# A change to a kernel

A Trainium2 kernel in Tile. Each change is traced through the code before it is run; then its result is given, and at the end why.

## The inputs

From the reference program:

~~~python
D_MODEL = 2048
BATCH = 1
SEQ = 256
DEPTH = 1
GDN_HEADS = 16
GDN_HEAD_K = 128
GDN_HEAD_V = 128
GDN_CONV = 4
GDN_CHUNK = 64
QK_W = GDN_HEADS * GDN_HEAD_K
V_W = GDN_HEADS * GDN_HEAD_V
SC_WIDTH = 2048
SC_CONV = 3
D_FF = -(-8 * D_MODEL // (3 * 256)) * 256
EPS = 1e-6
IN_SIZES = (QK_W, QK_W, V_W, V_W, GDN_HEADS, GDN_HEADS, SC_WIDTH, SC_WIDTH, SC_WIDTH, D_MODEL, D_MODEL)
IN_WIDTH = sum(IN_SIZES)
kernel_name = "hybrid_gdn_shortconv_gated_merge"
_drawn_inputs = setup_inputs
def setup_inputs(seed: int = 0) -> dict:
    key = jax.random.key(seed)
    ks = jax.random.split(key, 17)
    L = DEPTH
    nrm = lambda k, shape, fan_in: jax.random.normal(k, shape, jnp.float32) * (fan_in ** -0.5)
    gain = lambda k, shape: 1.0 + 0.02 * jax.random.normal(k, shape, jnp.float32)
    return {
        "x": jax.random.normal(ks[0], (BATCH, SEQ, D_MODEL), jnp.float32),
        "ln_mix_g": gain(ks[1], (L, D_MODEL)),
        "w_in": nrm(ks[2], (L, D_MODEL, IN_WIDTH), D_MODEL),
        "conv_qkv_w": nrm(ks[3], (L, GDN_CONV, 2 * QK_W + V_W), GDN_CONV),
        "A_log": jnp.log(jax.random.uniform(ks[4], (L, GDN_HEADS), jnp.float32, 1.0, 16.0)),
        "dt_bias": 0.1 * jax.random.normal(ks[5], (L, GDN_HEADS), jnp.float32),
        "gdn_norm_g": gain(ks[6], (L, GDN_HEAD_V)),
        "w_proj_a": nrm(ks[7], (L, V_W, D_MODEL), V_W),
        "conv_sc_w": nrm(ks[8], (L, SC_CONV, SC_WIDTH), SC_CONV),
        "w_proj_b": nrm(ks[9], (L, SC_WIDTH, D_MODEL), SC_WIDTH),
        "w_out": nrm(ks[10], (L, D_MODEL, D_MODEL), D_MODEL),
        "ln_ffn_g": gain(ks[11], (L, D_MODEL)),
        "w_gate": nrm(ks[12], (L, D_MODEL, D_FF), D_MODEL),
        "w_up": nrm(ks[13], (L, D_MODEL, D_FF), D_MODEL),
        "w_down": nrm(ks[14], (L, D_FF, D_MODEL), D_FF),
        "ln_final_g": gain(ks[15], (D_MODEL,)),
    }
def setup_inputs(seed=0):
    import zlib
    import numpy as np
    out = dict(_drawn_inputs(seed))
    spreads = {}
    factors = {'dt_bias': 8.0, 'gdn_norm_g': 8.0, 'ln_ffn_g': 4.446, 'ln_final_g': 2.748}
    for name, (base, spread) in spreads.items():
        noise = np.random.default_rng([zlib.crc32(name.encode()), seed]).standard_normal(out[name].shape)
        drawn = base * np.exp(spread * noise) if base else spread * noise
        out[name] = __import__('jax').numpy.asarray(drawn.astype(out[name].dtype))
    for name, factor in factors.items():
        out[name] = (out[name] * factor).astype(out[name].dtype)
    return out
~~~

## The kernel

This version passes the check below. Parts that the changes do not touch are left out, as marked.

~~~python
import math
from contextlib import ExitStack
import concourse.bass as bass
import concourse.tile as tile
from concourse import mybir
from concourse.masks import make_identity
from concourse._compat import with_exitstack
F32 = mybir.dt.float32
F32R = mybir.dt.float32r
AF = mybir.ActivationFunctionType
ALU = mybir.AluOpType
P = 128
T = 256
D = 2048
KD = D // P
H = 16
HG = 4
NG = H // HG
DFF = 5632
KF = DFF // P
W = 512
EPS = 1e-6
KGRP = 2
AHEAD = 2
# ... lines 25 to 30 stand in the diff
    tc: tile.TileContext,
    x: bass.AP,
    xT: bass.AP,
    w_in: bass.AP,
    w_ba: bass.AP,
    w_pa: bass.AP,
    w_pb: bass.AP,
    w_out: bass.AP,
    w_gate: bass.AP,
    w_up: bass.AP,
    w_down: bass.AP,
    ln_mix: bass.AP,
    ln_ffn: bass.AP,
    ln_fin: bass.AP,
    cqkv: bass.AP,
    csc: bass.AP,
    a_log: bass.AP,
    dt_bias: bass.AP,
    norm_g: bass.AP,
# ... lines 50 to 55 stand in the diff
    SC0 = 4 * NG
    GT0 = SC0 + 3 * NS
    ctx.enter_context(
        tc.manual_schedule(engines={ENG.PE, ENG.Activation, ENG.DVE, ENG.Pool, ENG.SP})
    )
    const = ctx.enter_context(tc.tile_pool(name="const", bufs=1))
    wpool = ctx.enter_context(tc.tile_pool(name="wpool", bufs=2))
    apool = ctx.enter_context(tc.tile_pool(name="apool", bufs=1))
    io = ctx.enter_context(tc.tile_pool(name="io", bufs=2))
    small = ctx.enter_context(tc.tile_pool(name="small", bufs=2))
# ... lines 66 to 69 left out
    def bank(nm):
        return ps_sm.tile([P, 512], F32, tag="sm", name=nm)
    def pair(pool, tag, nm):
        return tuple(
            pool.tile([P, HG, T], F32R, tag=f"{tag}{e}", name=f"{nm}{e}") for e in "hl"
        )
    order = []
    for g in range(NG):
        order += [(w_in[4 * g + i], KD) for i in range(4)]
    order += [(w_in[SC0 + i], KD) for i in range(3 * NS)]
    for br, wp in enumerate((w_pb, w_pa)):
        for n in range(NS):
            order += [(w_in[GT0 + br * NS + n], KD), (wp[n], KD)]
    order += [(w_out[n], KD) for n in range(NS)]
    for n in range(NF):
# ... lines 85 to 91 stand in the diff
            n = nxt[0]
            src, k0 = groups[n]
            raw = wpool.tile([P, KGRP, W], F32, tag="raw", name=f"raw{n}", bufs=4)
# ... lines 95 to 126 stand in the diff
                for m in range(2):
# ... lines 128 to 138 stand in the diff
    nc.sync.dma_start(g_mix, ln_mix)
    ident = const.tile([P, P], F32, name="ident")
    make_identity(nc, ident)
    ones = const.tile([P, P], F32, name="ones")
    nc.gpsimd.memset(ones, 1.0)
    upper = const.tile([P, P], F32, name="upper")
    lower = const.tile([P, P], F32, name="lower")
    nc.gpsimd.affine_select(
# ... lines 147 to 149 left out
    nc.gpsimd.affine_select(
        out=lower, in_=ones, pattern=[[-1, P]], compare_op=ALU.is_gt, fill=0.0,
# ... lines 152 to 155 left out
    def block_rows(dst, src, e, lo, hi):
        nb = P // e
        nc.gpsimd.affine_select(
            out=dst, in_=src, pattern=[[-e, nb], [0, e]], compare_op=ALU.is_ge,
            fill=0.0, base=-lo, channel_multiplier=1,
        )
        nc.gpsimd.affine_select(
            out=dst, in_=dst, pattern=[[e, nb], [0, e]], compare_op=ALU.is_gt,
            fill=0.0, base=hi, channel_multiplier=-1,
        )
    block_rows(
        dmask.rearrange("p (m e) -> p m e", e=BS), ones.rearrange("p (m e) -> p m e", e=BS), BS, 0, BS
# ... lines 168 to 176 left out
    nc.vector.tensor_reduce(
        out=par[:, 1:2], in_=lmask[:, 0, :], op=ALU.add, axis=mybir.AxisListType.X
    )
    nc.vector.tensor_scalar(
        out=par[:, 0:1], in0=par[:, 1:2], scalar1=-1.0 / BS, scalar2=None, op0=ALU.mult
    )
    nc.vector.tensor_scalar(
        out=par[:, 1:2], in0=par[:, 0:1], scalar1=-1.0, scalar2=-1.0, op0=ALU.mult, op1=ALU.add
    )
    lower_r = const.tile([P, P], F32R, name="lower_r")
    nc.vector.tensor_copy(lower_r, lower)
    ones_r = const.tile([P, P], F32R, name="ones_r")
    nc.vector.tensor_copy(ones_r, ones)
    g_ffn = const.tile([P, KD], F32, name="g_ffn")
    wc = const.tile([P, 3 * H, 4], F32, name="wc")
    wsc = const.tile([P, KD, 3], F32, name="wsc")
    alog = const.tile([P, H], F32, name="alog")
    dtb = const.tile([P, H], F32, name="dtb")
# ... lines 195 to 218 stand in the diff
    def rows_tile(nm):
        return io.tile([P, 2, W], F32, tag="rows", name=nm)
    def chan_tile(nm):
        return io.tile([P, HG, T], F32, tag="cv", name=nm)
# ... lines 223 to 243 stand in the diff
    xg = [pair(apool, f"a{n}", f"xg{n}") for n in range(NS)]
    oa = [pair(apool, f"s{n}", f"oa{n}") for n in range(NS)]
    ob = [pair(apool, f"s{NS + n}", f"ob{n}") for n in range(2)]
    pg = ExitStack()
    gp = pg.enter_context(tc.tile_pool(name="gp", bufs=1))
    wba = gp.tile([P, KD, 2 * H], F32, tag="R", name="wba")
    pba = ps_tc.tile([P, 512], F32, tag="tc", name="pba")
    pbv = [
# ... lines 252 to 281 stand in the diff
    gdec_r = const.tile([P, 2, 2, H], F32R, name="gdec_r")
    aj = const.tile([P, H], F32, name="aj")
    def scalars():
        for m in range(2):
            xm = gp.tile([P, D], F32, tag=("kq", "ua")[m], name=f"xm{m}")
            nc.sync.dma_start(xm, x[:, m, :])
            if m == 0:
# ... lines 289 to 331 stand in the diff
        if qk == 0:
            st["kq", g] = gp.tile([P, HG, 2, T], F32, tag="kq", name=f"kq_{g}")
            st["ss", g] = small.tile([P, 2, 2, HG], F32, tag="ss", name=f"ss_{g}")
        kq, ss = st["kq", g], st["ss", g]
        rows = rows_tile(f"rows_{nm}")
        evac_rows(pt, rows)
# ... lines 338 to 375 stand in the diff
    def post_v(g, pt):
        nm = f"v{g}"
        rows = rows_tile(f"rows_{nm}")
# ... lines 379 to 430 stand in the diff
                )
# ... lines 432 to 467 stand in the diff
                )
            yield
        NM = 2 * HG
        NB = P // BS
        ud = ua[:, :, 0, 0:3:2, :]
# ... lines 473 to 523 stand in the diff
            )
        yield
        M = gp.tile(shp, F32, tag="M", name=f"M_{g}")
        Z = gp.tile(shp, F32, tag="Z", name=f"Z_{g}")
        def each(nm, f, done):
            for cp in range(2):
                b = bank(f"{nm}_{g}_{cp}")
                bv = b.rearrange("p (c i n) -> p c i n", c=2, i=2)
                for c in range(2):
                    for i in range(2):
                        f(bv[:, c, i, :], 2 * cp + c, i)
# ... lines 535 to 554 stand in the diff
            yield
        v = st["v", g]
        u = gp.tile([P, 2, HG, P], F32, tag="M", name=f"u_{g}")
        w = gp.tile([P, HG, P], F32, tag="c32", name=f"w_{g}")
        def quad(nm, f):
            b = bank(nm)
            bv = b.rearrange("p (c n) -> p c n", n=P)
            for c in range(HG):
                f(bv[:, c, :], c)
# ... lines 564 to 584 stand in the diff
        zs = st["z", g]
        ssq = small.tile([P, 2, HG], F32, tag="so", name=f"so_{g}")
        ov = gp.tile([P, 2, HG, P], F32, tag="Z", name=f"ov_{g}")
# ... lines 588 to 633 stand in the diff
        evac_rows(pc, rows)
        yield
        ph_ = None
        while ("h", n) not in st:
# ... lines 638 to 644 stand in the diff
        yield
        y = chan_tile(f"sy{n}")
        st["y", n] = y
        for hp in range(2):
            ch = to_channels(rows, f"sc{n}", hp)
            for j in range(2):
                c = 2 * hp + j
                conv(ch[:, j, :], lambda i: wsc[:, HG * n + c, i:i + 1], 3, y[:, c, :])
            yield
    def post_b(n, pt):
        rows = rows_tile(f"scb{n}")
        evac_rows(pt, rows)
        yield
        y = st["y", n]
        for hp in range(2):
# ... lines 660 to 666 stand in the diff
    for n in range(NS):
        if n == 2:
            drain(last)
# ... lines 670 to 676 stand in the diff
        st["h", n] = product(xg, KD, f"sch{n}")
        pt = product(xg, KD, f"scb{n}")
        lastb = spawn(post_b(n, pt))
    mg = [
        lp.tile([P, 2, W], F32, tag=f"s{2 * NS + n // 2}{'hl'[n % 2]}", name=f"mg{n}") for n in range(NS)
    ]
    mm_ = []
    def post_m(n):
        yield
        hi, lo = mm_[n]
        for hp in range(2):
            ch = to_channels(mg[n], f"m{n}", hp)
            sl = slice(2 * hp, 2 * hp + 2)
            split(hi[:, sl, :], lo[:, sl, :], ch)
            yield
    for br, src in enumerate((ob, oa)):
        for n in range(NS):
            pt = product(xg, KD, f"gate{br}{n}")
            sg = rows_tile(f"sg_{br}_{n}")
            evac_rows(pt, sg, AF.Sigmoid)
            if br == 0 and n == 0:
                drain(lastb)
# ... lines 699 to 708 stand in the diff
    hg = [pair(apool, f"a{n}", f"hg{n}") for n in range(NS)]
    ssh = const.tile([P, 2, NS], F32, name="ssh")
    rh = const.tile([P, 2], F32, name="rh")
    def post_h(n):
# ... lines 713 to 719 stand in the diff
            for j in range(2):
                c = 2 * hp + j
                split(
                    hg[n][0][:, c, :], hg[n][1][:, c, :], ch[:, j, :],
                    scale=g_ffn[:, HG * n + c:HG * n + c + 1],
                )
# ... lines 726 to 739 stand in the diff
        yield
        hi, lo = ff[n]
        for hp in range(2):
            ch = to_channels(sg, f"ff{n}", hp)
            sl = slice(2 * hp, 2 * hp + 2)
            split(hi[:, sl, :], lo[:, sl, :], ch)
            yield
    for n in range(NF):
        pt = product(hg, KD, f"fg{n}")
        if n == 0:
# ... lines 750 to 759 stand in the diff
        ff.append(pair(apool if n < NS + 2 else lp, f"s{n}", f"ff{n}"))
# ... lines 761 to 791 stand in the diff
    KT = w.shape[0] // P
    return np.ascontiguousarray(
        np.stack([w[:, c:c + W].reshape(KT, P, W).transpose(1, 0, 2) for c in cols])
    )
def kernel(**inputs):
    import numpy as np
    import concourse.bacc as _bacc
    from concourse.bass_utils import run_bass_kernel_spmd as _run
# ... lines 800 to 802 left out
    q0, k0, v0, z0, ba0 = 0, D, 2 * D, 3 * D, 4 * D
    b0 = ba0 + 2 * H
    c0, h0, ga0, gb0 = b0 + D, b0 + 2 * D, b0 + 3 * D, b0 + 4 * D
    cols = []
    for g in range(NG):
        cols += [k0 + g * W, q0 + g * W, v0 + g * W, z0 + g * W]
    for n in range(D // W):
        cols += [c0 + n * W, h0 + n * W, b0 + n * W]
    for n in range(D // W):
        cols.append(gb0 + n * W)
    for n in range(D // W):
        cols.append(ga0 + n * W)
    dc = [n * W for n in range(D // W)]
    fc = [n * W for n in range(DFF // W)]
    arrays_l = [
        ("x", np.ascontiguousarray(x.reshape(2, P, D).transpose(1, 0, 2))),
        ("xT", np.ascontiguousarray(x.T.reshape(KD, P, T).transpose(1, 0, 2))),
        ("w_in", _chunks(w_in, cols)),
        ("w_ba", np.ascontiguousarray(w_in[:, ba0:ba0 + 2 * H].reshape(KD, P, 2 * H).transpose(1, 0, 2))),
# ... lines 822 to 827 left out
        ("ln_mix", np.ascontiguousarray(a["ln_mix_g"][0].reshape(KD, P).T)),
        ("ln_ffn", np.ascontiguousarray(a["ln_ffn_g"][0].reshape(KD, P).T)),
        ("ln_fin", np.ascontiguousarray(np.broadcast_to(a["ln_final_g"], (P, D)))),
# ... lines 831 to 838 left out
    for name, arr in arrays_l:
        arrays[f"in_{name}_dram"] = arr
        args.append(
            nc.dram_tensor(f"in_{name}_dram", arr.shape, mybir.dt.from_np(arr.dtype), kind="ExternalInput").ap()
        )
    args.append(nc.dram_tensor("out_0_dram", (P, 2, D), F32, kind="ExternalOutput").ap())
# ... lines 845 to 849 left out
~~~

## The check

Each version is built for the chip and then run in the instruction-level simulator with its race detector on. The run must end, and the outputs must be finite and agree with the reference within bounds. A version can fail by a data race, a semaphore race, a deadlock, NaN or inf, wrong values, a read of memory that it has not written, or a refusal by the build. The simulator fills memory that was never written with NaN and refuses most reads of bytes that still belong to an earlier tile. Tile gives a tile its slot at its first write; tiles of one tag take their slots in the order in which the code first writes them, while other ready work may be reordered; a deadlock over slots is found when the kernel is built.

## Change 1, to the kernel above

~~~diff
--- before.py
+++ after.py
@@ -25,6 +25,39 @@
 BS = 16
 LEVELS = (16, 32, 64)
 ENG = mybir.EngineType
+class Pace:
+    RATE = {"act": (200.0, 0.84), "dve": (70.0, 1.04), "pool": (100.0, 2.3)}
+    def __init__(self):
+        self.t = {"pe": 0.0, "act": 0.0, "dve": 0.0, "pool": 0.0}
+        self.chain = None
+    def spend(self, eng, ns):
+        start = self.t[eng] if self.chain is None else max(self.t[eng], self.chain)
+        self.t[eng] = start + ns
+        if self.chain is not None:
+            self.chain = self.t[eng]
+class Lane:
+    def __init__(self, pace, eng, key):
+        self.pace, self.eng, self.key = pace, eng, key
+    def __getattr__(self, name):
+        f = getattr(self.eng, name)
+        def call(*a, **k):
+            out = k["out"] if "out" in k else a[0]
+            n = math.prod(out.shape[1:])
+            if name == "dma_start":
+                if self.pace.chain is not None:
+                    self.pace.chain += 2800.0
+            elif self.key == "pe":
+                one = name == "transpose"
+                rhs = None if one else (k["rhs"] if "rhs" in k else a[2])
+                cyc = 2 * n if one else n if rhs.dtype == F32R else 4 * n
+                self.pace.spend("pe", max(60, cyc) / 2.4 + 3.0)
+            else:
+                if name == "tensor_reduce":
+                    n = math.prod((k["in_"] if "in_" in k else a[1]).shape[1:])
+                fixed, rate = Pace.RATE[self.key]
+                self.pace.spend(self.key, fixed + rate * n)
+            return f(*a, **k)
+        return call
 @with_exitstack
 def tile_gdn_shortconv_layer(
     ctx: ExitStack,
@@ -50,6 +83,11 @@
     out: bass.AP,
 ):
     nc = tc.nc
+    pace = Pace()
+    pe = Lane(pace, nc.tensor, "pe")
+    act = Lane(pace, nc.scalar, "act")
+    dve = Lane(pace, nc.vector, "dve")
+    pool = Lane(pace, nc.gpsimd, "pool")
     PS = bass.MemoryType.PSUM
     NS = D // W
     NF = DFF // W
@@ -85,7 +123,7 @@
         order += [(w_gate[n], KD), (w_up[n], KD)]
     order += [(w_down[n], KF) for n in range(NS)]
     groups = [(src, k0) for src, KT in order for k0 in range(0, KT, KGRP)]
-    ready = {}
+    ready, freed = {}, {}
     nxt = [0, 0]
     def ensure(i):
         while nxt[0] <= min(i, len(groups) - 1):
@@ -95,32 +133,39 @@
             nc.sync.dma_start(raw, src[:, k0:k0 + KGRP, :])
             wh = wpool.tile([P, KGRP, W], F32R, tag="wh", name=f"wh{n}", bufs=AHEAD + 1)
             wl = wpool.tile([P, KGRP, W], F32R, tag="wl", name=f"wl{n}", bufs=AHEAD + 1)
-            nc.scalar.copy(wh, raw)
-            nc.vector.tensor_tensor(wl, raw, wh, op=ALU.subtract)
-            ready[n] = (wh, wl)
+            chain, pace.chain = pace.chain, freed.get(n - AHEAD - 1, 0.0)
+            act.copy(wh, raw)
+            dve.tensor_tensor(wl, raw, wh, op=ALU.subtract)
+            ready[n] = (wh, wl, pace.chain)
+            pace.chain = chain
             nxt[0] += 1
     tasks = []
-    def step():
+    def step(force=False):
         for t in list(tasks):
+            if not force and t[1] > pace.t["pe"]:
+                continue
+            pace.chain = t[1]
             try:
-                next(t)
+                next(t[0])
+                t[1] = pace.chain
             except StopIteration:
                 tasks.remove(t)
+            pace.chain = None
     def drain(t):
         while t in tasks:
-            step()
-    def spawn(t):
+            step(True)
+    def spawn(gen):
+        t = [gen, pace.t["pe"]]
         tasks.append(t)
         return t
-    def product(stat, KT, nm, before=None):
+    def product(stat, KT, nm, after=None):
         pt = [ps_mm.tile([P, W], F32, tag="mm", name=f"mm{m}_{nm}") for m in range(2)]
         for k0 in range(0, KT, KGRP):
-            if before is not None:
-                before(k0)
             i = nxt[1]
             nxt[1] += 1
             ensure(i)
-            wh, wl = ready.pop(i)
+            wh, wl, at = ready.pop(i)
+            pace.t["pe"] = max(pace.t["pe"], at)
             for j in range(KGRP):
                 k = k0 + j
                 hi, lo = stat[k // HG]
@@ -128,11 +173,14 @@
                     sl = slice(m * P, (m + 1) * P)
                     trio = ((hi, wh), (lo, wh), (hi, wl))
                     for e, (a, w) in enumerate(trio):
-                        nc.tensor.matmul(
+                        pe.matmul(
                             pt[m], a[:, k % HG, sl], w[:, j, :],
                             start=(k == 0 and e == 0), stop=(k == KT - 1 and e == 2),
                         )
-            ensure(i + AHEAD + (before is None))
+            freed[i] = pace.t["pe"]
+            if after is not None:
+                after(k0 // KGRP)
+            ensure(i + AHEAD + 1)
             step()
         return pt
     g_mix = const.tile([P, KD], F32, name="g_mix")
@@ -195,24 +243,24 @@
     ng = const.tile([P, P], F32, name="ng")
     def split(hi, lo, src, scale=None):
         if scale is None:
-            nc.scalar.copy(hi, src)
-            nc.vector.tensor_tensor(lo, src, hi, op=ALU.subtract)
+            act.copy(hi, src)
+            dve.tensor_tensor(lo, src, hi, op=ALU.subtract)
         else:
-            nc.scalar.activation(hi, src, AF.Copy, scale=scale)
-            nc.vector.scalar_tensor_tensor(
+            act.activation(hi, src, AF.Copy, scale=scale)
+            dve.scalar_tensor_tensor(
                 out=lo, in0=src, scalar=scale, in1=hi, op0=ALU.mult, op1=ALU.subtract
             )
     def rsqrt(v, n, nm, scale):
         t = small.tile([P, n], F32, tag=f"rs_t{n}", name=f"rst_{nm}")
-        nc.vector.tensor_scalar(out=t, in0=v, scalar1=scale, scalar2=EPS, op0=ALU.mult, op1=ALU.add)
+        dve.tensor_scalar(out=t, in0=v, scalar1=scale, scalar2=EPS, op0=ALU.mult, op1=ALU.add)
         y = small.tile([P, n], F32, tag=f"rs_y{n}", name=f"rsy_{nm}")
-        nc.scalar.activation(y, t, AF.Ln)
-        nc.scalar.activation(y, y, AF.Exp, scale=-0.5)
+        act.activation(y, t, AF.Ln)
+        act.activation(y, y, AF.Exp, scale=-0.5)
         u = small.tile([P, n], F32, tag=f"rs_u{n}", name=f"rsu_{nm}")
-        nc.vector.tensor_tensor(u, y, y, op=ALU.mult)
-        nc.vector.tensor_tensor(u, u, t, op=ALU.mult)
-        nc.vector.tensor_scalar(out=u, in0=u, scalar1=-0.5, scalar2=1.5, op0=ALU.mult, op1=ALU.add)
-        nc.vector.tensor_tensor(y, y, u, op=ALU.mult)
+        dve.tensor_tensor(u, y, y, op=ALU.mult)
+        dve.tensor_tensor(u, u, t, op=ALU.mult)
+        dve.tensor_scalar(out=u, in0=u, scalar1=-0.5, scalar2=1.5, op0=ALU.mult, op1=ALU.add)
+        dve.tensor_tensor(y, y, u, op=ALU.mult)
         return y, t
     def bc(ap, n):
         return ap.unsqueeze(2).broadcast_to([P, ap.shape[1], n])
@@ -223,21 +271,21 @@
     rx = const.tile([P, 2], F32, name="rx")
     def evac_rows(pt, dst, func=AF.Copy):
         for m in range(2):
-            nc.scalar.activation(dst[:, m, :], pt[m], func, scale=rx[:, m:m + 1])
+            act.activation(dst[:, m, :], pt[m], func, scale=rx[:, m:m + 1])
     def to_channels(rows, nm, hp):
         b = ps_tc.tile([P, 512], F32, tag="tc", name=f"tc_{nm}_{hp}")
         bv = b.rearrange("p (h t) -> p h t", t=T)
         for j in range(2):
             c = 2 * hp + j
             for m in range(2):
-                nc.tensor.transpose(
+                pe.transpose(
                     bv[:, j, m * P:(m + 1) * P], rows[:, m, c * P:(c + 1) * P], ident
                 )
         return bv
     def conv(src, wt, taps, y):
-        nc.vector.tensor_scalar(out=y, in0=src, scalar1=wt(taps - 1), scalar2=None, op0=ALU.mult)
+        act.activation(y, src, AF.Copy, scale=wt(taps - 1))
         for s in range(1, taps):
-            nc.vector.scalar_tensor_tensor(
+            dve.scalar_tensor_tensor(
                 out=y[:, s:], in0=src[:, :T - s], scalar=wt(taps - 1 - s), in1=y[:, s:],
                 op0=ALU.mult, op1=ALU.add,
             )
@@ -252,30 +300,34 @@
         pba[:, 0:2 * H],
         ps_tc.tile([P, 512], F32, tag="tc", name="pbb")[:, 0:2 * H],
     ]
-    def load_x(k0):
-        if k0 % HG:
+    xqs = []
+    def load_x(n):
+        xt = io.tile([P, HG, T], F32, tag="rows", name=f"xt{n}")
+        nc.sync.dma_start(xt, xT[:, n * HG:n * HG + HG, :])
+        xq = chan_tile(f"xq{n}")
+        xqs.append(xq)
+        hi, lo = xg[n]
+        dve.tensor_tensor(xq, xt, bc(g_mix[:, n * HG:n * HG + HG], T), op=ALU.mult)
+        dve.tensor_copy(hi, xq)
+        dve.tensor_tensor(lo, xq, hi, op=ALU.subtract)
+    def after_first(i):
+        if i % 2 == 0:
             return
-        n = k0 // HG
-        xt = io.tile([P, HG, T], F32, tag="rows", name=f"xt{n}")
-        nc.sync.dma_start(xt, xT[:, k0:k0 + HG, :])
-        if n == 0:
-            ensure(0)
-            nc.sync.dma_start(wba, w_ba)
-        xq = chan_tile(f"xq{n}")
-        hi, lo = xg[n]
+        n = i // 2
         for j in range(HG):
-            k = k0 + j
-            nc.vector.tensor_scalar(
-                out=xq[:, j, :], in0=xt[:, j, :], scalar1=g_mix[:, k:k + 1], scalar2=None, op0=ALU.mult
-            )
-            split(hi[:, j, :], lo[:, j, :], xq[:, j, :])
-        for j in range(HG):
-            k = k0 + j
+            k = HG * n + j
             for m in range(2):
-                nc.tensor.matmul(
-                    pbv[m], xq[:, j, m * P:(m + 1) * P], wba[:, k, :],
+                pe.matmul(
+                    pbv[m], xqs[n][:, j, m * P:(m + 1) * P], wba[:, k, :],
                     start=(k == 0), stop=(k == KD - 1),
                 )
+        if n + 2 < NS:
+            load_x(n + 2)
+    load_x(0)
+    ensure(0)
+    load_x(1)
+    ensure(1)
+    nc.sync.dma_start(wba, w_ba)
     ssx = const.tile([P, 2], F32, name="ssx")
     beta = const.tile([P, 2, H], F32, name="beta")
     gdec = const.tile([P, 2, H], F32, name="gdec")
@@ -289,43 +341,45 @@
                 nc.sync.dma_start(wc, cqkv)
                 nc.sync.dma_start(alog, a_log)
                 nc.sync.dma_start(dtb, dt_bias)
-            nc.scalar.activation(xm, xm, AF.Square, accum_out=ssx[:, m:m + 1])
+            act.activation(xm, xm, AF.Square, accum_out=ssx[:, m:m + 1])
         nc.sync.dma_start(ng, norm_g)
         nc.sync.dma_start(wsc, csc)
         nc.sync.dma_start(g_ffn, ln_ffn)
         rx_, _ = rsqrt(ssx, 2, "x", 1.0 / D)
-        nc.vector.tensor_copy(rx, rx_)
+        dve.tensor_copy(rx, rx_)
     def scalars2():
+        yield
         ba = small.tile([P, 2, 2 * H], F32, tag="ba", name="ba", bufs=1)
         for m in range(2):
-            nc.vector.tensor_scalar(
+            dve.tensor_scalar(
                 out=ba[:, m, :], in0=pbv[m], scalar1=rx[:, m:m + 1], scalar2=None, op0=ALU.mult
             )
-        nc.scalar.activation(beta, ba[:, :, 0:H], AF.Sigmoid)
+        act.activation(beta, ba[:, :, 0:H], AF.Sigmoid)
         sx = small.tile([P, 2, H], F32, tag="spx", name="sp_x", bufs=1)
-        nc.vector.tensor_tensor(
+        dve.tensor_tensor(
             sx, ba[:, :, H:2 * H], dtb.unsqueeze(1).broadcast_to([P, 2, H]), op=ALU.add
         )
         sa = small.tile([P, 2, H], F32, tag="spa", name="sp_a", bufs=1)
-        nc.vector.scalar_tensor_tensor(
+        dve.scalar_tensor_tensor(
             out=sa, in0=sx, scalar=-1.0, in1=sx, op0=ALU.mult, op1=ALU.min
         )
-        nc.scalar.activation(sa, sa, AF.Exp)
-        nc.scalar.activation(sa, sa, AF.Ln, bias=1.0)
-        nc.vector.scalar_tensor_tensor(
+        act.activation(sa, sa, AF.Exp)
+        act.activation(sa, sa, AF.Ln, bias=1.0)
+        dve.scalar_tensor_tensor(
             out=sa, in0=sx, scalar=0.0, in1=sa, op0=ALU.max, op1=ALU.add
         )
-        nc.scalar.activation(alog, alog, AF.Exp)
-        nc.vector.scalar_tensor_tensor(
+        act.activation(alog, alog, AF.Exp)
+        dve.scalar_tensor_tensor(
             out=gdec, in0=sa, scalar=-1.0, in1=alog.unsqueeze(1).broadcast_to([P, 2, H]),
             op0=ALU.mult, op1=ALU.mult,
         )
-        nc.vector.tensor_copy(gdec_r[:, 0], gdec)
-        nc.vector.tensor_tensor(gdec_r[:, 1], gdec, gdec_r[:, 0], op=ALU.subtract)
+        yield
+        dve.tensor_copy(gdec_r[:, 0], gdec)
+        dve.tensor_tensor(gdec_r[:, 1], gdec, gdec_r[:, 0], op=ALU.subtract)
         yield
         b = bank("aj")
-        nc.tensor.matmul(b[:, :H], lower, gdec[:, 0, :], start=True, stop=True)
-        nc.vector.tensor_copy(aj, b[:, :H])
+        pe.matmul(b[:, :H], lower, gdec[:, 0, :], start=True, stop=True)
+        dve.tensor_copy(aj, b[:, :H])
     st = {}
     def post_qk(g, qk, pt):
         nm = f"{'kq'[qk]}{g}"
@@ -338,38 +392,43 @@
         yield
         y = chan_tile(f"cv_{nm}")
         off = H if qk == 0 else 0
-        ch = [to_channels(rows, nm, hp) for hp in range(2)]
-        for c in range(HG):
-            conv(ch[c // 2][:, c % 2, :], lambda i: wc[:, off + HG * g + c, i:i + 1], 4, y[:, c, :])
-            if c % 2:
-                nc.scalar.activation(kq[:, c - 1:c + 1, qk, :], y[:, c - 1:c + 1, :], AF.Silu)
+        for hp in range(2):
+            ch = to_channels(rows, nm, hp)
+            yield
+            for j in range(2):
+                c = 2 * hp + j
+                conv(ch[:, j, :], lambda i: wc[:, off + HG * g + c, i:i + 1], 4, y[:, c, :])
                 yield
+            act.activation(kq[:, c - 1:c + 1, qk, :], y[:, c - 1:c + 1, :], AF.Silu)
         sq = chan_tile(f"sq_{nm}")
-        nc.scalar.activation(sq, kq[:, :, qk, :], AF.Square)
+        act.activation(sq, kq[:, :, qk, :], AF.Square)
         yield
         sb = bank(f"ssb_{nm}")
         for m in range(2):
             for c in range(HG):
-                nc.tensor.matmul(
+                pe.matmul(
                     sb[:, m * HG + c:m * HG + c + 1], sq[:, c, m * P:(m + 1) * P], ones[:, 0:1],
                     start=True, stop=True,
                 )
-        nc.vector.tensor_copy(
+        dve.tensor_copy(
             ss[:, :, qk, :], sb[:, :2 * HG].rearrange("p (m c) -> p m c", c=HG)
         )
+        st["kk" if qk == 0 else "qq", g] = True
         if qk == 0:
             return
+        while ("kk", g) not in st:
+            yield
         yield
         r_, t_ = rsqrt(ss.rearrange("p m q c -> p (m q c)"), 4 * HG, f"qk{g}", 1.0)
         rr = r_.rearrange("p (m q c) -> p m q c", m=2, q=2)
         tt = t_.rearrange("p (m q c) -> p m q c", m=2, q=2)
         s_ = small.tile([P, 2, HG], F32, tag="s_", name=f"s_{g}")
-        nc.vector.tensor_tensor(s_, rr[:, :, 0, :], rr[:, :, 0, :], op=ALU.mult)
-        nc.vector.tensor_tensor(s_, s_, beta[:, :, HG * g:HG * g + HG], op=ALU.mult)
+        dve.tensor_tensor(s_, rr[:, :, 0, :], rr[:, :, 0, :], op=ALU.mult)
+        dve.tensor_tensor(s_, s_, beta[:, :, HG * g:HG * g + HG], op=ALU.mult)
         vs = small.tile([P, 2, HG], F32, tag="vs", name=f"vs_{g}")
-        nc.vector.tensor_tensor(vs, tt[:, :, 0, :], rr[:, :, 0, :], op=ALU.mult)
+        dve.tensor_tensor(vs, tt[:, :, 0, :], rr[:, :, 0, :], op=ALU.mult)
         rq = small.tile([P, 2, HG], F32, tag="rq", name=f"rq_{g}")
-        nc.vector.tensor_scalar(
+        dve.tensor_scalar(
             out=rq, in0=rr[:, :, 1, :], scalar1=float(P) ** -0.5, scalar2=None, op0=ALU.mult
         )
         st["sc", g] = (s_, vs, rq)
@@ -379,52 +438,54 @@
         evac_rows(pt, rows)
         yield
         y = chan_tile(f"cv_{nm}")
-        ch = [to_channels(rows, nm, hp) for hp in range(2)]
-        for c in range(HG):
-            conv(ch[c // 2][:, c % 2, :], lambda i: wc[:, 2 * H + HG * g + c, i:i + 1], 4, y[:, c, :])
-            if c % 2:
-                nc.scalar.activation(y[:, c - 1:c + 1, :], y[:, c - 1:c + 1, :], AF.Silu)
+        for hp in range(2):
+            ch = to_channels(rows, nm, hp)
+            yield
+            for j in range(2):
+                c = 2 * hp + j
+                conv(ch[:, j, :], lambda i: wc[:, 2 * H + HG * g + c, i:i + 1], 4, y[:, c, :])
                 yield
+            act.activation(y[:, c - 1:c + 1, :], y[:, c - 1:c + 1, :], AF.Silu)
+        while ("sc", g) not in st or g > 0 and ("done", g - 1) not in st:
+            yield
         vs = st["sc", g][1]
         v = gp.tile([P, 2, HG, P], F32, tag="v", name=f"v_{g}")
         for m in range(2):
             b = bank(f"vt_{g}_{m}")
             for c in range(HG):
-                nc.tensor.transpose(
+                pe.transpose(
                     b[:, c * P:(c + 1) * P], y[:, c, m * P:(m + 1) * P], ident
                 )
-            nc.vector.tensor_tensor(
+            dve.tensor_tensor(
                 v[:, m], b.rearrange("p (c n) -> p c n", n=P), bc(vs[:, m, :], P), op=ALU.mult
             )
         st["v", g] = v
     def post_z(g, pt):
         zs = gp.tile([P, 2, HG, P], F32, tag="z", name=f"zs_{g}")
         for m in range(2):
-            nc.scalar.activation(
+            act.activation(
                 zs[:, m].rearrange("p c n -> p (c n)"), pt[m], AF.Silu, scale=rx[:, m:m + 1]
             )
-            nc.gpsimd.tensor_tensor(
+            pool.tensor_tensor(
                 zs[:, m], zs[:, m], ng.unsqueeze(1).broadcast_to([P, HG, P]), op=ALU.mult
             )
         st["z", g] = zs
     def core(g):
-        while ("sc", g) not in st or ("done", g - 1) not in st and g > 0:
-            yield
-        kq = st["kq", g]
-        s_, vs, rq = st["sc", g]
+        while ("done", g - 1) not in st and g > 0:
+            yield
         hs = slice(HG * g, HG * g + HG)
         up_b = upper.unsqueeze(1).broadcast_to([P, HG, P])
         gd = [gp.tile([P, 2, HG, P], F32R, tag=f"b{m}", name=f"gd{m}_{g}") for m in range(2)]
         for m in range(2):
             for e in range(2):
-                nc.vector.tensor_tensor(gd[m][:, e], up_b, bc(gdec_r[:, e, m, hs], P), op=ALU.mult)
+                dve.tensor_tensor(gd[m][:, e], up_b, bc(gdec_r[:, e, m, hs], P), op=ALU.mult)
         yield
         em = gp.tile([P, HG, 2, P], F32, tag="M", name=f"em_{g}")
         em2 = gp.tile([P, HG, P], F32, tag="c32", name=f"em2_{g}")
         for blk in range(3):
             b = bank(f"dec_{g}_{blk}")
             for e in range(2):
-                nc.tensor.matmul(
+                pe.matmul(
                     b, ones_r if blk == 1 else lower_r,
                     gd[min(blk, 1)][:, e].rearrange("p c n -> p (c n)"),
                     start=(e == 0), stop=(e == 1),
@@ -432,36 +493,41 @@
             bv = b.rearrange("p (c n) -> p c n", n=P)
             if blk == 1:
                 for c in range(HG):
-                    nc.scalar.activation(
+                    act.activation(
                         em[:, c, blk, :], bv[:, c, :], AF.Exp, bias=aj[:, HG * g + c:HG * g + c + 1]
                     )
             else:
                 dst = em2 if blk else em[:, :, 0, :]
-                nc.scalar.activation(dst, bv, AF.Exp)
-                nc.gpsimd.tensor_tensor(dst, dst, up_b, op=ALU.mult)
-        yield
+                act.activation(dst, bv, AF.Exp)
+                pool.tensor_tensor(dst, dst, up_b, op=ALU.mult)
+            yield
+        yield
+        while ("sc", g) not in st:
+            yield
+        kq = st["kq", g]
+        s_, vs, rq = st["sc", g]
         ua = gp.tile([P, HG, 2, 3, P], F32, tag="ua", name=f"ua_{g}")
         for cp in range(2):
             for c in (2 * cp, 2 * cp + 1):
                 b = bank(f"gr0_{g}_{c}")
-                nc.tensor.matmul(
+                pe.matmul(
                     b, kq[:, c, 0, 0:P], kq[:, c].rearrange("p q t -> p (q t)"), start=True, stop=True
                 )
-                nc.vector.scalar_tensor_tensor(
+                dve.scalar_tensor_tensor(
                     out=ua[:, c, :, 0:2, :], in0=b.rearrange("p (q i n) -> p q i n", q=2, i=2),
                     scalar=s_[:, 0, c:c + 1],
                     in1=em[:, c, 0:2, :].unsqueeze(1).broadcast_to([P, 2, 2, P]),
                     op0=ALU.mult, op1=ALU.mult,
                 )
-            yield
+                yield
             b = bank(f"gr1_{g}_{cp}")
             bv = b.rearrange("p (c q n) -> p c q n", c=2, q=2)
             for j in range(2):
                 c = 2 * cp + j
-                nc.tensor.matmul(
+                pe.matmul(
                     bv[:, j], kq[:, c, 0, P:T], kq[:, c, :, P:T], start=True, stop=True
                 )
-                nc.vector.scalar_tensor_tensor(
+                dve.scalar_tensor_tensor(
                     out=ua[:, c, :, 2, :], in0=bv[:, j], scalar=s_[:, 1, c:c + 1],
                     in1=em2[:, c, :].unsqueeze(1).broadcast_to([P, 2, P]),
                     op0=ALU.mult, op1=ALU.mult,
@@ -473,51 +539,51 @@
         c32 = gp.tile([P, HG, 2, 32], F32, tag="c32", name=f"c32_{g}")
         for q in range(4):
             qs = slice(32 * q, 32 * q + 32)
-            nc.vector.tensor_copy(c32[qs], ud[qs, :, :, 32 * q:32 * q + 32])
+            dve.tensor_copy(c32[qs], ud[qs, :, :, 32 * q:32 * q + 32])
         c16 = gp.tile([P, HG, 2, BS], F32, tag="c16", name=f"c16_{g}")
-        nc.vector.tensor_scalar(
+        dve.tensor_scalar(
             out=c16, in0=c32[:, :, :, 0:BS], scalar1=par[:, 0:1], scalar2=None, op0=ALU.mult
         )
-        nc.vector.scalar_tensor_tensor(
+        dve.scalar_tensor_tensor(
             out=c16, in0=c32[:, :, :, BS:32], scalar=par[:, 1:2], in1=c16, op0=ALU.mult, op1=ALU.add
         )
         d0 = dram.tile([NM, P, BS], F32, tag="d0", name=f"d0_{g}")
-        nc.gpsimd.dma_start(d0.rearrange("m p c -> p m c"), c16.rearrange("p h i c -> p (h i) c"))
+        pool.dma_start(d0.rearrange("m p c -> p m c"), c16.rearrange("p h i c -> p (h i) c"))
         ub = gp.tile([NM * NB, BS, BS], F32, tag="ub", name=f"ub_{g}")
-        nc.gpsimd.dma_start(ub, d0.rearrange("m (b r) c -> (m b) r c", r=BS))
+        pool.dma_start(ub, d0.rearrange("m (b r) c -> (m b) r c", r=BS))
         def masked(li):
             t = gp.tile([P, HG, 2, P], F32, tag=f"b{li}", name=f"b{li}_{g}")
             mk = lmask[:, li, :].unsqueeze(1).broadcast_to([P, 2, P])
             for c in range(HG):
-                nc.gpsimd.tensor_tensor(t[:, c], ud[:, c], mk, op=ALU.mult)
+                pool.tensor_tensor(t[:, c], ud[:, c], mk, op=ALU.mult)
             return t
+        at = pace.chain
         bm = [masked(li) for li in range(len(LEVELS))]
-        for _ in range(3):
-            yield
+        pace.chain = at
+        yield
         rb = gp.tile([NM * NB, BS, BS], F32, tag="rb", name=f"rb_{g}")
-        nc.vector.memset(rb, 0.0)
-        nc.vector.memset(rb.rearrange("p r c -> p (r c)")[:, 0:BS * BS:BS + 1], 1.0)
+        dve.memset(rb, 0.0)
+        dve.memset(rb.rearrange("p r c -> p (r c)")[:, 0:BS * BS:BS + 1], 1.0)
         tmp = gp.tile([NM * NB, BS, BS], F32, tag="tb", name=f"tb_{g}")
         for i in range(1, BS):
-            nc.vector.tensor_tensor(
+            dve.tensor_tensor(
                 tmp[:, 0:i, 0:i], rb[:, 0:i, 0:i],
                 ub[:, 0:i, i].unsqueeze(1).broadcast_to([NM * NB, i, i]), op=ALU.mult,
             )
-            nc.vector.tensor_reduce(
+            dve.tensor_reduce(
                 out=rb[:, 0:i, i], in_=tmp[:, 0:i, 0:i], op=ALU.add, axis=mybir.AxisListType.X
             )
-            if i in (6, 11):
+            if i in (6, 9, 12, 14):
                 yield
         d1 = dram.tile([NM, P, BS], F32, tag="d1", name=f"d1_{g}")
-        nc.gpsimd.dma_start(d1.rearrange("m (b r) c -> (m b) r c", r=BS), rb)
+        pool.dma_start(d1.rearrange("m (b r) c -> (m b) r c", r=BS), rb)
         rc = gp.tile([P, NM, BS], F32, tag="c16", name=f"rc_{g}")
-        nc.gpsimd.dma_start(rc, d1.rearrange("m p c -> p m c"))
-        for _ in range(3):
-            yield
+        pool.dma_start(rc, d1.rearrange("m p c -> p m c"))
+        yield
         shp = [P, HG, 2, P]
         R = gp.tile(shp, F32, tag="R", name=f"R_{g}")
         for c in range(NM):
-            nc.vector.tensor_tensor(
+            dve.tensor_tensor(
                 R[:, c // 2, c % 2, :].rearrange("p (b e) -> p b e", e=BS),
                 rc[:, c, :].unsqueeze(1).broadcast_to([P, NB, BS]),
                 dmask.rearrange("p (b e) -> p b e", e=BS), op=ALU.mult,
@@ -535,20 +601,20 @@
                 done(slice(2 * cp, 2 * cp + 2), bv)
         for li in range(2):
             each(
-                "fl", lambda o, c, i: nc.tensor.transpose(o, R[:, c, i, :], ident),
-                lambda s, o: nc.scalar.copy(M[:, s], o),
+                "fl", lambda o, c, i: pe.transpose(o, R[:, c, i, :], ident),
+                lambda s, o: act.copy(M[:, s], o),
             )
             yield
             each(
-                "z", lambda o, c, i: nc.tensor.matmul(
+                "z", lambda o, c, i: pe.matmul(
                     o, bm[li][:, c, i, :], M[:, c, i, :], start=True, stop=True),
-                lambda s, o: nc.scalar.copy(Z[:, s], o),
+                lambda s, o: act.copy(Z[:, s], o),
             )
             yield
             each(
-                "y", lambda o, c, i: nc.tensor.matmul(
+                "y", lambda o, c, i: pe.matmul(
                     o, Z[:, c, i, :], R[:, c, i, :], start=True, stop=True),
-                lambda s, o: nc.vector.tensor_tensor(R[:, s], R[:, s], o, op=ALU.subtract),
+                lambda s, o: dve.tensor_tensor(R[:, s], R[:, s], o, op=ALU.subtract),
             )
             yield
         while ("v", g) not in st:
@@ -564,21 +630,21 @@
             return bv
         for m in range(2):
             if m == 1:
-                b = quad(f"uc_{g}", lambda o, c: nc.tensor.matmul(
+                b = quad(f"uc_{g}", lambda o, c: pe.matmul(
                     o, ua[:, c, 0, 1, :], u[:, 0, c, :], start=True, stop=True))
-                nc.vector.tensor_tensor(v[:, 1], v[:, 1], b, op=ALU.subtract)
+                dve.tensor_tensor(v[:, 1], v[:, 1], b, op=ALU.subtract)
                 yield
-            b = quad(f"uw_{g}_{m}", lambda o, c: nc.tensor.matmul(
+            b = quad(f"uw_{g}_{m}", lambda o, c: pe.matmul(
                 o, R[:, c, m, :], v[:, m, c, :], start=True, stop=True))
-            nc.scalar.copy(w, b)
-            yield
-            b = quad(f"ut_{g}_{m}", lambda o, c: nc.tensor.matmul(
+            act.copy(w, b)
+            yield
+            b = quad(f"ut_{g}_{m}", lambda o, c: pe.matmul(
                 o, bm[2][:, c, m, :], w[:, c, :], start=True, stop=True))
-            nc.vector.tensor_tensor(v[:, m], v[:, m], b, op=ALU.subtract)
-            yield
-            b = quad(f"u_{g}_{m}", lambda o, c: nc.tensor.matmul(
+            dve.tensor_tensor(v[:, m], v[:, m], b, op=ALU.subtract)
+            yield
+            b = quad(f"u_{g}_{m}", lambda o, c: pe.matmul(
                 o, R[:, c, m, :], v[:, m, c, :], start=True, stop=True))
-            nc.scalar.copy(u[:, m], b)
+            act.copy(u[:, m], b)
             yield
         while ("z", g) not in st:
             yield
@@ -588,46 +654,48 @@
         for m in range(2):
             def om(o, c):
                 if m == 0:
-                    nc.tensor.matmul(o, ua[:, c, 1, 0, :], u[:, 0, c, :], start=True, stop=True)
+                    pe.matmul(o, ua[:, c, 1, 0, :], u[:, 0, c, :], start=True, stop=True)
                 else:
-                    nc.tensor.matmul(o, ua[:, c, 1, 1, :], u[:, 0, c, :], start=True, stop=False)
-                    nc.tensor.matmul(o, ua[:, c, 1, 2, :], u[:, 1, c, :], start=False, stop=True)
+                    pe.matmul(o, ua[:, c, 1, 1, :], u[:, 0, c, :], start=True, stop=False)
+                    pe.matmul(o, ua[:, c, 1, 2, :], u[:, 1, c, :], start=False, stop=True)
             b = quad(f"o{m}_{g}", om)
-            nc.vector.tensor_tensor(ov[:, m], b, bc(rq[:, m, :], P), op=ALU.mult)
             for c in range(HG):
                 jk = small.tile([P, P], F32, tag="jk", name=f"jk_{g}_{m}_{c}", bufs=1)
-                nc.scalar.activation(jk, ov[:, m, c, :], AF.Square, accum_out=ssq[:, m, c:c + 1])
-            nc.gpsimd.tensor_tensor(ov[:, m], ov[:, m], zs[:, m], op=ALU.mult)
+                act.activation(
+                    jk, b[:, c, :], AF.Square, scale=rq[:, m, c:c + 1], accum_out=ssq[:, m, c:c + 1]
+                )
+            dve.tensor_tensor(ov[:, m], b, zs[:, m], op=ALU.mult)
             yield
         ro, _ = rsqrt(ssq.rearrange("p m c -> p (m c)"), 2 * HG, f"o{g}", 1.0 / P)
-        for m in range(2):
-            nc.vector.tensor_tensor(ov[:, m], ov[:, m], bc(ro[:, m * HG:(m + 1) * HG], P), op=ALU.mult)
-        yield
+        dve.tensor_tensor(ro, ro, rq.rearrange("p m c -> p (m c)"), op=ALU.mult)
+        for m in range(2):
+            dve.tensor_tensor(ov[:, m], ov[:, m], bc(ro[:, m * HG:(m + 1) * HG], P), op=ALU.mult)
         yield
         for hp in range(2):
             b = bank(f"oc_{g}_{hp}")
             bv = b.rearrange("p (h t) -> p h t", t=T)
             for j in range(2):
                 for m in range(2):
-                    nc.tensor.transpose(bv[:, j, m * P:(m + 1) * P], ov[:, m, 2 * hp + j, :], ident)
+                    pe.transpose(bv[:, j, m * P:(m + 1) * P], ov[:, m, 2 * hp + j, :], ident)
             sl = slice(2 * hp, 2 * hp + 2)
             split(oa[g][0][:, sl, :], oa[g][1][:, sl, :], bv)
+            yield
         st["done", g] = True
     last = None
     for g in range(NG):
+        pt = product(xg, KD, f"k{g}", after=None if g else after_first)
         if g == 0:
-            pt = product(xg, KD, f"k{g}", before=load_x)
             scalars()
             spawn(scalars2())
-        else:
-            pt = product(xg, KD, f"k{g}")
         spawn(post_qk(g, 0, pt))
+        last = spawn(core(g))
         pt = product(xg, KD, f"q{g}")
         spawn(post_qk(g, 1, pt))
-        last = spawn(core(g))
         pt = product(xg, KD, f"v{g}")
         spawn(post_v(g, pt))
         pt = product(xg, KD, f"z{g}")
+        while g and ("done", g - 1) not in st:
+            step(True)
         post_z(g, pt)
     def post_p(n, pc, ph):
         rows = rows_tile(f"scc{n}")
@@ -638,7 +706,7 @@
             yield
         ph_ = st["h", n]
         for m in range(2):
-            nc.vector.scalar_tensor_tensor(
+            dve.scalar_tensor_tensor(
                 out=rows[:, m, :], in0=ph_[m], scalar=rx[:, m:m + 1], in1=rows[:, m, :],
                 op0=ALU.mult, op1=ALU.mult,
             )
@@ -660,7 +728,7 @@
             ch = to_channels(rows, f"scb{n}", hp)
             sl = slice(2 * hp, 2 * hp + 2)
             yv = y[:, sl, :]
-            nc.vector.tensor_tensor(yv, yv, ch, op=ALU.mult)
+            dve.tensor_tensor(yv, yv, ch, op=ALU.mult)
             split(ob[n][0][:, sl, :], ob[n][1][:, sl, :], yv)
             yield
     lp = None
@@ -670,7 +738,7 @@
             pg.close()
             lp = ctx.enter_context(tc.tile_pool(name="late", bufs=1))
             xh = lp.tile([P, 2, D], F32, name="xh")
-            nc.gpsimd.dma_start(xh, x)
+            pool.dma_start(xh, x)
             ob += [pair(lp, f"s{NS + i}", f"ob{i}") for i in (2, 3)]
         pt = product(xg, KD, f"scc{n}")
         spawn(post_p(n, pt, None))
@@ -699,10 +767,10 @@
             pt = product(src, KD, f"proj{br}{n}")
             for m in range(2):
                 if br == 0:
-                    nc.vector.tensor_tensor(mg[n][:, m, :], pt[m], sg[:, m, :], op=ALU.mult)
+                    dve.tensor_tensor(mg[n][:, m, :], pt[m], sg[:, m, :], op=ALU.mult)
                 else:
-                    nc.vector.tensor_tensor(sg[:, m, :], pt[m], sg[:, m, :], op=ALU.mult)
-                    nc.vector.tensor_tensor(mg[n][:, m, :], mg[n][:, m, :], sg[:, m, :], op=ALU.add)
+                    dve.tensor_tensor(sg[:, m, :], pt[m], sg[:, m, :], op=ALU.mult)
+                    dve.tensor_tensor(mg[n][:, m, :], mg[n][:, m, :], sg[:, m, :], op=ALU.add)
             if br == 1:
                 mm_.append(pair(apool if n < 2 else lp, f"s{NS + n}", f"m{n}"))
                 lastm = spawn(post_m(n))
@@ -713,7 +781,7 @@
         cs = slice(n * W, (n + 1) * W)
         jk = rows_tile(f"jkh{n}")
         for m in range(2):
-            nc.scalar.activation(jk[:, m, :], xh[:, m, cs], AF.Square, accum_out=ssh[:, m, n:n + 1])
+            act.activation(jk[:, m, :], xh[:, m, cs], AF.Square, accum_out=ssh[:, m, n:n + 1])
         yield
         for hp in range(2):
             ch = to_channels(xh[:, :, cs], f"h{n}", hp)
@@ -726,14 +794,14 @@
             yield
         if n == NS - 1:
             sst = const.tile([P, 2], F32, name="sst")
-            nc.vector.tensor_reduce(out=sst, in_=ssh, op=ALU.add, axis=mybir.AxisListType.X)
+            dve.tensor_reduce(out=sst, in_=ssh, op=ALU.add, axis=mybir.AxisListType.X)
             r_, _ = rsqrt(sst, 2, "h", 1.0 / D)
-            nc.vector.tensor_copy(rh, r_)
+            dve.tensor_copy(rh, r_)
     for n in range(NS):
         cs = slice(n * W, (n + 1) * W)
         pt = product(mm_, KD, f"out{n}")
         for m in range(2):
-            nc.vector.tensor_tensor(xh[:, m, cs], pt[m], xh[:, m, cs], op=ALU.add)
+            dve.tensor_tensor(xh[:, m, cs], pt[m], xh[:, m, cs], op=ALU.add)
         lasth = spawn(post_h(n))
     ff = []
     def post_f(n, sg):
@@ -750,10 +818,10 @@
             drain(lasth)
         sg = rows_tile(f"fsg{n}")
         for m in range(2):
-            nc.scalar.activation(sg[:, m, :], pt[m], AF.Silu, scale=rh[:, m:m + 1])
+            act.activation(sg[:, m, :], pt[m], AF.Silu, scale=rh[:, m:m + 1])
         pt = product(hg, KD, f"fu{n}")
         for m in range(2):
-            nc.vector.scalar_tensor_tensor(
+            dve.scalar_tensor_tensor(
                 out=sg[:, m, :], in0=pt[m], scalar=rh[:, m:m + 1], in1=sg[:, m, :],
                 op0=ALU.mult, op1=ALU.mult,
             )
@@ -761,31 +829,31 @@
         lastf = spawn(post_f(n, sg))
     lnf = [io.tile([P, D // 2], F32, tag="cv", name=f"lnf{i}") for i in range(2)]
     for i in range(2):
-        nc.gpsimd.dma_start(lnf[i], ln_fin[:, i * (D // 2):(i + 1) * (D // 2)])
+        pool.dma_start(lnf[i], ln_fin[:, i * (D // 2):(i + 1) * (D // 2)])
     ssy = const.tile([P, 2, NS], F32, name="ssy")
     for n in range(NS):
         cs = slice(n * W, (n + 1) * W)
         pt = product(ff, KF, f"dn{n}")
         jk = rows_tile(f"jky{n}")
         for m in range(2):
-            nc.vector.tensor_tensor(xh[:, m, cs], pt[m], xh[:, m, cs], op=ALU.add)
-            nc.scalar.activation(jk[:, m, :], xh[:, m, cs], AF.Square, accum_out=ssy[:, m, n:n + 1])
-        for m in range(2):
-            nc.vector.tensor_tensor(
+            dve.tensor_tensor(xh[:, m, cs], pt[m], xh[:, m, cs], op=ALU.add)
+            act.activation(jk[:, m, :], xh[:, m, cs], AF.Square, accum_out=ssy[:, m, n:n + 1])
+        for m in range(2):
+            dve.tensor_tensor(
                 xh[:, m, cs], xh[:, m, cs], lnf[n // 2][:, (n % 2) * W:(n % 2 + 1) * W], op=ALU.mult
             )
     sty = const.tile([P, 2], F32, name="sty")
-    nc.vector.tensor_reduce(out=sty, in_=ssy, op=ALU.add, axis=mybir.AxisListType.X)
+    dve.tensor_reduce(out=sty, in_=ssy, op=ALU.add, axis=mybir.AxisListType.X)
     ry, _ = rsqrt(sty, 2, "y", 1.0 / D)
     for n in range(2):
         cs = slice(n * (D // 2), (n + 1) * (D // 2))
         for m in range(2):
             if m == 0:
-                nc.vector.tensor_scalar(
+                dve.tensor_scalar(
                     out=xh[:, m, cs], in0=xh[:, m, cs], scalar1=ry[:, m:m + 1], scalar2=None, op0=ALU.mult
                 )
             else:
-                nc.scalar.activation(xh[:, m, cs], xh[:, m, cs], AF.Copy, scale=ry[:, m:m + 1])
+                act.activation(xh[:, m, cs], xh[:, m, cs], AF.Copy, scale=ry[:, m:m + 1])
             nc.sync.dma_start(out[:, m, cs], xh[:, m, cs])
 def _chunks(w, cols):
     import numpy as np
~~~

### Trace

1. Hunks, in order.
- `Pace`, `Lane`: trace-time clocks; each call is forwarded to the same engine method. No memory.
- `ensure`/`step`/`drain`/`spawn`: tasks become `[gen, time]`; a task is skipped while `t[1] > pace.t["pe"]`. Touches `ready`, `freed` and the `raw`/`wh`/`wl` prefetch.
- `product`: `before` becomes `after`, and `ensure(i + AHEAD + 1)` always.
- `conv`: first tap moves from Vector to Scalar.
- `load_x`/`after_first`: tags `rows` and `cv`, `xg` pairs, `pbv` banks, `wba`.
- `scalars2`: two added yields; `gdec`, `gdec_r`, `aj`.
- `post_qk`/`post_v`: more yields, `kk` flag, a wait on `done` in `post_v`.
- `core`: spawned earlier, its wait on `("sc", g)` moved below the decay part; output norm reordered.
- Group loop: `core` spawned after the k product; forced steps before `post_z`.
- The rest: engine handles renamed to lanes.

2. Lane forwarding. `out = k["out"] if "out" in k else a[0]` only estimates cost, and `return f(*a, **k)` issues the real call. `dve.memset(rb, 0.0)` has `a[0]`; `tensor_reduce` passes `in_`. The `pe.matmul` calls put rhs at `a[2]`. Nothing of the data changes here.

3. Weight prefetch. `wh` and `wl` have `bufs=AHEAD + 1` = 3 slots. After group i's matmuls, `ensure(i + 3)` writes group i+3 into the slot of group i, whose readers are already traced. At i = 0 group 3 takes group 0's slot. The last call is clipped by `min(i, len(groups) - 1)`. The initial `ensure(0)` and `ensure(1)` only advance the same counter. Closed by the position after the matmul loop.

4. First product. `load_x(0)` and `load_x(1)` fill both `cv` and both `rows` slots. At i = 1, `after_first` issues 8 matmuls from `xqs[0]`, then `load_x(2)` reuses that slot. At i = 3, `load_x(3)` follows the reads of `xqs[1]`. Groups 4 and 5 need `xg[2]`, written at i = 1; groups 6 and 7 need `xg[3]`, written at i = 3. At i = 5 and 7 only the `pbv` matmuls run, the last with k = 15 and `stop`. All reads have an earlier writer.

5. `conv` on Scalar: `act.activation(y, src, AF.Copy, scale=wt(taps - 1))` reads PSUM, writes SBUF, and takes a `[P, 1]` pointer scale. The Trainium skill states that ScalarE may read PSUM and computes `func(scale * in + bias)`. The operands are legal.

6. Does the moved wait in `core` still cover everything `core` reads? The removed line was `while ("sc", g) not in st or ("done", g - 1) not in st and g > 0:`. The new first line is `while ("done", g - 1) not in st and g > 0:`. The `sc` test now stands after the three decay blocks. Above it, `core` reads `gdec_r`, `aj`, `upper`, `lower_r` and `ones_r`. The masks are written at setup. `gdec_r` and `aj` are written only by `scalars2`, so the order of the two tasks in group 0 must be run by hand.

7. Group 0, task list. Product k0 calls `step()` eight times with no tasks. Then come `scalars()`, `spawn(scalars2())`, `spawn(post_qk(0, 0, pt))` and `last = spawn(core(0))`. None of these calls `step`. The list is [scalars2, post_qk, core], each with `t[1]` equal to the PE time at its spawn. That clock never falls, so on the first `step()` inside product q0 `t[1] > pace.t["pe"]` is false for all three: none is skipped.

8. First step of product q0, i = 8.
- `scalars2`: the new `yield` at its top returns before any instruction. `gdec` is not written.
- `post_qk`: evacuates rows with `rx`, which `scalars()` wrote through `dve.tensor_copy(rx, rx_)`; yields.
- `core(0)`: `g > 0` is false, so the loop does not yield. It allocates `gd` and issues `dve.tensor_tensor(gd[m][:, e], up_b, bc(gdec_r[:, e, m, hs], P), op=ALU.mult)` for four (m, e) pairs.

`gdec_r` has had no write at this point. Its writers are `dve.tensor_copy(gdec_r[:, 0], gdec)` and the subtract after it, which `scalars2` reaches only on its third entry (first entry: top yield; second: up to `gdec`; third: `gdec_r`).

9. Could some other ordering put the write first? Entries come at most one per `step()`, and `scalars2` is at most one entry ahead of `core`. Both vector instructions are traced on the same engine, the reader first, and the kernel opens `manual_schedule` for DVE. Dependencies follow access history, so the later copy becomes a write after a read, not a producer. `gdec_r` comes from `const.tile([P, 2, 2, H], ...)` with no memset in the printed lines, and it is declared just before `scalars`. The read therefore meets a tile with no writer.

10. `aj` has the same fault. `core` at its third entry runs blk 1 with `bias=aj[:, HG * g + c:...]`; `scalars2` writes `aj` on its fourth entry. Pacing could delay `core` there, so that second fault depends on the clocks, while step 8's does not.

11. Remaining places, briefly. For g ≥ 1 `core` waits for `done`, long after `scalars2` ended, so only group 0 is hit. `post_v` waits on both `sc` and `done` before taking tag `v`. The loop `while g and ("done", g - 1) not in st` ahead of `post_z` lets the old `z` reader finish first. In the output part `rq` moves from `ov` into the Square's `scale` and into `ro`; scaling the square by `rq` and multiplying `ro` by `rq` gives the same product, so the values agree.

12. Weighing. The read of `gdec_r` in `core(0)` precedes any write on every pace of the clocks, in the first step of product q0. NaN would spread through `gd`, the decay blocks and the outputs, but the unwritten read is met first. A builder might reject the read of a tile that has no slot, which is the lesser alternative. The forecast is a failure by reading memory never written.

Verdict before the run: it reads memory that it has not written, or goes out of bounds (chance of passing: 4 in 100).

### Result

The version read memory that it had not written, or went out of bounds.

~~~text
RuntimeError: Attempt to read data for sbuf tensor gdec_r_178 (id: 57) accessed memory that's uninitialized
~~~

## Trying a fix

Steps 6 to 8 found this fault: `gdec_r_178` (id 57) is the const tile `gdec_r`, read by `core(0)` before `scalars2` writes it. Step 10's `aj` depends on the same order. A flag set after the `aj` copy covers both while the early spawn stays; `post_b` gets a like wait for `y`.

~~~diff
--- before.py
+++ after.py
@@ -381,4 +381,5 @@
         pe.matmul(b[:, :H], lower, gdec[:, 0, :], start=True, stop=True)
         dve.tensor_copy(aj, b[:, :H])
+        st["gates"] = True
     st = {}
     def post_qk(g, qk, pt):
@@ -472,5 +473,5 @@
         st["z", g] = zs
     def core(g):
-        while ("done", g - 1) not in st and g > 0:
+        while "gates" not in st or ("done", g - 1) not in st and g > 0:
             yield
         hs = slice(HG * g, HG * g + HG)
@@ -713,5 +714,4 @@
         yield
         y = chan_tile(f"sy{n}")
-        st["y", n] = y
         for hp in range(2):
             ch = to_channels(rows, f"sc{n}", hp)
@@ -720,8 +720,11 @@
                 conv(ch[:, j, :], lambda i: wsc[:, HG * n + c, i:i + 1], 3, y[:, c, :])
             yield
+        st["y", n] = y
     def post_b(n, pt):
         rows = rows_tile(f"scb{n}")
         evac_rows(pt, rows)
         yield
+        while ("y", n) not in st:
+            yield
         y = st["y", n]
         for hp in range(2):
~~~

`core(0)` now yields until the fourth entry of `scalars2` has issued the writes of `gdec_r` and `aj`; nothing in `scalars2` waits for `core`, so no cycle arises. Forced steps also run every task. The main risk is a second fault hidden so far: single slots such as `kq`, or the two `cv` and `rows` slots, reused by a task that the clocks let run ahead. The step counts leave room, so passing is likelier. Chance of passing: 77 in 100.

The patched version passed the check.

The run confirms that one flag, set after the `aj` copy, closes the unwritten read; the patched version was not run on a chip. It cures the fault and keeps the early spawn. The try credits the fourth entry of `scalars2` with both writes; the third entry issues those of `gdec_r`, the fourth that of `aj`. The flag orders slightly more than the fault needs: of the tiles that `scalars2` writes, the `gd` multiplies read only `gdec_r`, yet they are now traced after the `aj` copy too. The `post_b` wait was not tested alone, so it is not proven. `kq` has one slot, and `post_qk(g, 0)` still has no test that `core(g - 1)` has finished reading it.

## Why change 1 failed

The simulator refuses most reads of bytes that have not been written when the read runs; the message shows it for this one. Here the writes exist, but they are traced after the read. A wait on a flag orders only the writes traced before that flag is set, and for g = 0 the remaining opening test never waits.

Before the change `core` was spawned after product q0 and waited for `sc`, which `post_qk(0, 1)` sets. By then the eight steps of product q0 had run both entries of the old `scalars2`.

A chip would be harmed too: the reader is issued before the writer on the same engine, so the decay would use leftover SBUF bytes (not run).

The trace in hindsight. The forecast was right, by the right cause; steps 7 and 8 decided it. Step 9 is false in "`scalars2` is at most one entry ahead of `core`": the lead is one entry at the first step, but `step()` may skip `core` later while `scalars2` advances, as step 10 itself allows. The finding does not need it.

The result settles step 12's doubt about a build refusal: the simulator met the read. The `aj` fault of step 10 was not reached (not run); the patched version closes it, since the flag follows the `aj` copy. No step asked whether a later `post_qk` may take tag `kq` too early, or whether `post_b` may read `y` before `post_p` has written it; the patched version guards the second only. Step 1's last item, "The rest: engine handles renamed to lanes", is too narrow: in `core` both `for _ in range(3):` waits became single yields and the `BS` loop now yields at 6, 9, 12 and 14. The finding does not rest on this.

To carry over. When a generator task is spawned earlier and its wait moved down, list each tile read above the new wait, find the entry of the writer task that issues the last write the read needs, and check that this entry is traced before the read in every order in which the tasks may be stepped. A removed flag test may also have covered tiles it never named.
